# A change to a kernel

A Trainium2 kernel in raw Bass. Each change is traced through the code before it is run; then its result is given, and at the end why.

## The inputs

From the reference program:

~~~python
D_MODEL = 1024
BATCH = 1
SEQ = 256
DEPTH = 2
GRID_W = 64
CTX_LEN = 256
N_HEADS = 8
QK_NOPE = 64
QK_ROPE = 32
V_DIM = 64
Q_RANK = 384
KV_RANK = 256
QK_DIM = QK_NOPE + QK_ROPE
ROPE_BASE = 10000.0
Q_BLOCK = 128
CONV_WIDTH = 512
CONV_K = 3
FOURIER_GROUPS = 4
FOURIER_GROUP_CH = 128
FOURIER_WIDTH = FOURIER_GROUPS * FOURIER_GROUP_CH
N_EXPERTS = 32
TOP_K = 4
F_EXPERT = 256
F_SHARED = 256
ROUTED_SCALE = 2.5
N_BRANCHES = 3
EPS = 1e-6
KV_END = KV_RANK + QK_ROPE
Q_END = KV_END + Q_RANK
CB_END = Q_END + CONV_WIDTH
CC_END = CB_END + CONV_WIDTH
CX_END = CC_END + CONV_WIDTH
FOUR_END = CX_END + FOURIER_WIDTH
PROJ_WIDTH = FOUR_END + N_BRANCHES * D_MODEL
kernel_name = "hybrid_mla_conv_fourier_moe_dit"
_drawn_inputs = setup_inputs
def setup_inputs(seed: int = 0) -> dict:
    key = jax.random.key(seed)
    ks = jax.random.split(key, 29)
    f32 = jnp.float32
    def nrm(k, shape, scale):
        return jax.random.normal(k, shape, f32) * scale
    D, L = D_MODEL, DEPTH
    return {
        "x": nrm(ks[0], (BATCH, SEQ, D), 1.0),
        "c": nrm(ks[1], (BATCH, D), 1.0),
        "ctx": nrm(ks[2], (BATCH, CTX_LEN, D), 1.0),
        "c_ctx": nrm(ks[3], (D,), 1.0),
        "w_ada": nrm(ks[4], (L, D, 6 * D), 0.5 * D ** -0.5),
        "b_ada": nrm(ks[5], (L, 6 * D), 0.02),
        "g_pre_mix": 1.0 + nrm(ks[6], (L, D), 0.02),
        "g_post_mix": 1.0 + nrm(ks[7], (L, D), 0.02),
        "g_pre_ffn": 1.0 + nrm(ks[8], (L, D), 0.02),
        "g_post_ffn": 1.0 + nrm(ks[9], (L, D), 0.02),
        "w_in": nrm(ks[10], (L, D, PROJ_WIDTH), D ** -0.5),
        "b_gate": nrm(ks[11], (L, N_BRANCHES * D), 0.02),
        "g_q": 1.0 + nrm(ks[12], (L, Q_RANK), 0.02),
        "w_uq": nrm(ks[13], (L, Q_RANK, N_HEADS * QK_DIM), Q_RANK ** -0.5),
        "g_kv": 1.0 + nrm(ks[14], (L, KV_RANK), 0.02),
        "w_ukv": nrm(ks[15], (L, KV_RANK, N_HEADS * (QK_NOPE + V_DIM)), KV_RANK ** -0.5),
        "w_mla_out": nrm(ks[16], (L, N_HEADS * V_DIM, D), (N_HEADS * V_DIM) ** -0.5),
        "conv_w": nrm(ks[17], (L, CONV_K, CONV_WIDTH), CONV_K ** -0.5),
        "w_conv_out": nrm(ks[18], (L, CONV_WIDTH, D), CONV_WIDTH ** -0.5),
        "w_four_out": nrm(ks[19], (L, FOURIER_WIDTH, D), FOURIER_WIDTH ** -0.5),
        "w_out": nrm(ks[20], (L, D, D), D ** -0.5),
        "w_router": nrm(ks[21], (L, D, N_EXPERTS), D ** -0.5),
        "b_router": nrm(ks[22], (L, N_EXPERTS), 0.01),
        "w_gate_e": nrm(ks[23], (L, N_EXPERTS, D, F_EXPERT), D ** -0.5),
        "w_up_e": nrm(ks[24], (L, N_EXPERTS, D, F_EXPERT), D ** -0.5),
        "w_down_e": nrm(ks[25], (L, N_EXPERTS, F_EXPERT, D), F_EXPERT ** -0.5),
        "w_gate_s": nrm(ks[26], (L, D, F_SHARED), D ** -0.5),
        "w_up_s": nrm(ks[27], (L, D, F_SHARED), D ** -0.5),
        "w_down_s": nrm(ks[28], (L, F_SHARED, D), F_SHARED ** -0.5),
    }
def setup_inputs(seed=0):
    import zlib
    import numpy as np
    out = dict(_drawn_inputs(seed))
    spreads = {}
    factors = {'g_post_ffn': 4.169, 'b_gate': 3.202, 'g_q': 8.0, 'g_kv': 8.0}
    for name, (base, spread) in spreads.items():
        noise = np.random.default_rng([zlib.crc32(name.encode()), seed]).standard_normal(out[name].shape)
        drawn = base * np.exp(spread * noise) if base else spread * noise
        out[name] = __import__('jax').numpy.asarray(drawn.astype(out[name].dtype))
    for name, factor in factors.items():
        out[name] = (out[name] * factor).astype(out[name].dtype)
    return out
~~~

## The kernel

This version passes the check below. Parts that the changes do not touch are left out, as marked.

~~~python
import numpy as np
import concourse.bass as bass
from concourse import mybir
from concourse.alu_op_type import AluOpType as ALU
from contextlib import ExitStack
DM, DEPTH, GRID_W = 1024, 2, 64
H, NOPE, ROPE, VD = 8, 64, 32, 64
QK = NOPE + ROPE
QR, KVR = 384, 256
CONV = 512
FG, FC = 4, 128
NE, TOPK, FE = 32, 4, 256
ROUTED_SCALE, EPS = 2.5, 1e-6
ROPE_BASE = 10000.0
P = 128
KC = DM // P
NTILE = 4
# ... lines 18 to 22 left out
BANKS = 8
ATT_SCALE = QK ** -0.5
ACTIVE = [NTILE, 2]
CAP = [P, P // 2]
# ... lines 27 to 29 left out
UNROLL = 4
BLOCKS = NE // UNROLL
# ... lines 32 to 50 left out
def attention_steps(l):
    units = attention_units(l)
    last = ACTIVE[l] // 2 - 1
# ... lines 54 to 155 left out
def hybrid_layers(nc, I, C, out):
# ... lines 157 to 160 left out
    def sb(name, shape, dt=f32):
        return ctx.enter_context(nc.sbuf_tensor(name, shape, dt))
    def sb_over(name, shape, first, views):
        with ExitStack() as lent:
            if first:
                lent.enter_context(nc.sbuf_tensor(name + "_skip", [P, first], f32))
            under = [lent.enter_context(nc.sbuf_tensor(n, size, f32r)) for n, size in views]
        return (sb(name, shape), *under)
    def one(name):
        return ctx.enter_context(nc.semaphore(name))
    def by_layer(name):
        return [one(f"{name}_{l}") for l in range(DEPTH)]
    with ctx:
        xres = sb("xres", [P, NTILE, DM])
        hT, h_lo = sb_over("hT", [P, KC, NTILE * P], 0, [("h_lo", [P, KC, NTILE * P])])
        ring, ring_lo = sb_over("ring", [P, SLOTS, 4096], 0, [("ring_lo", [P, SLOTS, 4096])])
        bT, bT_lo = sb_over("bT", [P, 4, 512], 0, [("bT_lo", [P, 4, 512])])
        cT, br_hi = sb_over("cT", [P, 4, 512], 0, [("br_hi", [P, 4, 512])])
        fT, fT_lo = sb_over("fT", [P, 4, 512], 0, [("fT_lo", [P, 4, 512])])
        tmp2 = sb("tmp2", [P, 2, 512])
        qkv, m_lo, qk_lo = sb_over("qkv", [P, 8192], 0, [("m_lo", [P, KC, 512]), ("qk_lo", [P, 4096])])
# ... lines 182 to 264 left out
        cols = lambda a, b: route[:, a:b].rearrange("p (t e) -> p t e", e=NE)
# ... lines 266 to 270 left out
        row_of_item = m_lo[:, 4:8, :].rearrange("p a b -> p (a b)").rearrange("p (n c) -> p n c", c=P)
        id_of_item = oT_lo[:, :, :].rearrange("p a b -> p (a b)").rearrange("p (n c) -> p n c", c=P)
        absent = qkv[:, 512:512 + P]
        oh_tmp = tmp2[:, 0, :].rearrange("p (t k e) -> p t k e", t=NTILE, k=TOPK)
        turn = qkv[:, 640:640 + MAX_ITEMS]
        score_T = tmp2[0:NE, 1, :]
        silu_s = act_s = tmp2
        dn_s = hT[:, 0:4, :].rearrange("p a b -> p (a b)").rearrange("p (k n) -> p k n", k=2)
        diag = [[head[:, 512 * i + P * k:512 * i + P * k + P] for k in range(TOPK)] for i in range(2)]
        late_junk = oT_b[:, 0:DM]
        acc = qkv[:, 0:4096].rearrange("p (t d) -> p t d", t=NTILE)
        hrow = [(probs_b if t < 2 else probsT_b)[:, DM * (t % 2):DM * (t % 2) + DM] for t in range(NTILE)]
        tab = wr[:, :, :].rearrange("p k e -> p (k e)").bitcast(u32)
        row_y = tab[:, 0:P + 1]
        row_g = [head[:, 1536:1537 + P].bitcast(u32), oT_b[:, 512:513 + P].bitcast(u32)]
        item_col, item_expert = tab[0:1, 136:136 + MAX_ITEMS], tab[0:1, 184:184 + MAX_ITEMS]
        wide = [DM, DM // 2]
        xg = [(probs_b if u < 2 else probsT_b)[:, DM * (u % 2):DM * (u % 2) + DM] for u in range(4)]
        xT = [oT_b[:, DM * j:DM * j + DM] for j in range(2)]
        x_hi = [oT_lo[:, 2 * j:2 * j + 2, :].rearrange("p a b -> p (a b)") for j in range(2)]
        x_lo = [h_lo[:, 4 + 2 * j:6 + 2 * j, :].rearrange("p a b -> p (a b)") for j in range(2)]
        pair = lambda w, j: w[:, :, 2 * j:2 * j + 2, :]
        e_hi = m_lo[:, :, :].rearrange("p k (a n) -> p a k n", a=2)
# ... lines 294 to 299 stand in the diff
        dn = [w.rearrange("p (k n) -> p k n", k=2) for w in
              (cT[:, :, :].rearrange("p a b -> p (a b)"), fT[:, :, :].rearrange("p a b -> p (a b)"),
               qkv[:, 4096:6144], qkv[:, 6144:8192])]
        picked = [[part_.rearrange("p (k d) -> p k d", k=2) for part_ in halves] for halves in
# ... lines 304 to 310 left out
        ada_d = [nc.dram_tensor(f"ada_{l}", (2, 6 * DM), f32, kind="Internal").ap() for l in range(DEPTH)]
        grow_d = [nc.dram_tensor(f"grow_{l}", (4, DM), f32, kind="Internal").ap() for l in range(DEPTH)]
        h_rows = scratch("h_rows", lambda l: (P * ACTIVE[l], DM), f32)
        y_rows = scratch("y_rows", lambda l: (P * ACTIVE[l] * TOPK, DM), f32)
        ps = ctx.enter_context(nc.psum_tensor("ps", [P, BANKS * 512], f32))
        psum_full = one("psum_full")
        emptied = {"act": one("emptied_by_act"), "dve": one("emptied_by_dve")}
        x_loaded = [one("x_loaded"), one("ctx_loaded")]
        consts_loaded, out_stored = one("consts_loaded"), one("out_stored")
        slot_loaded = {i: one(f"slot_loaded_{i}") for i in ("0", "0b", "1", "1b", "2", "2b", "3", "3b", "r2")}
        by_buffer = lambda name: [[one(f"{name}_{l}_{u}") for u in range(UNROLL)] for l in range(DEPTH)]
        gu_loaded, dn_loaded = by_buffer("gu_loaded"), by_buffer("dn_loaded")
        x_gathered, y_stored = by_buffer("x_gathered"), by_buffer("y_stored")
        params_loaded = by_layer("params_loaded")
        dft_loaded = one("dft_loaded")
        cond_loaded = one("cond_loaded")
# ... lines 327 to 337 left out
        conv_ready = by_layer("conv_ready")
        kpe_ready = one("kpe_ready")
        qrope_ready = one("qrope_ready")
        max_ready = by_layer("max_ready")
        prob_ready = by_layer("prob_ready")
        h_hi_ready, h_lo_ready = by_layer("h_hi_ready"), by_layer("h_lo_ready")
        w_hi_ready, w_lo_ready = by_layer("w_hi_ready"), by_layer("w_lo_ready")
        br_hi_ready, br_lo_ready = by_layer("br_hi_ready"), by_layer("br_lo_ready")
        v_hi_ready, v_lo_ready = by_layer("v_hi_ready"), by_layer("v_lo_ready")
        merged = by_layer("merged")
        x_updated = by_layer("x_updated")
        mask_ready = one("mask_ready")
        tri_loaded = one("tri_loaded")
        id_ready = one("id_ready")
        needed_ready = one("needed_ready")
        turn_ready = one("turn_ready")
        rows_ready = one("rows_ready")
        now_ready = by_layer("now_ready")
        h_stored = one("h_stored")
        sdn_loaded = one("sdn_loaded")
        acc_full, diag_ready = one("acc_full"), one("diag_ready")
        xt_full = by_layer("xt_full")
        gu_full = by_layer("gu_full")
        gu_part, e_hi_ready, e_lo_ready = one("gu_part"), one("e_hi_ready"), one("e_lo_ready")
        at_full = by_layer("at_full")
        y_full = by_layer("y_full")
        xt_act, xt_dve = by_layer("xt_act"), by_layer("xt_dve")
# ... lines 365 to 371 stand in the diff
        def wait_full(eng, *key):
            eng.wait_ge(psum_full, G.at[key] + 1)
        def wait_emptied(eng, *key):
            owner, n = G.emptied_at[G.at[key]]
            eng.wait_ge(emptied[owner], n)
        def bank(*key):
            b = G.at[key] % BANKS
            return ps[:, 512 * b:512 * b + 512]
        stream = []
        item_at, last_reader, loads, before = {}, [], [], []
# ... lines 382 to 397 left out
        area_lo = {"0": ring_lo[:, 0, :], "1": ring_lo[:, 1, :], "2": qk_lo[:, :], "3": ring_lo[:, 3, :]}
        first_item = []
# ... lines 400 to 405 left out
        for l in range(DEPTH):
            at = lambda w, k0, k1: w.rearrange("(k p) n -> p k n", p=P)[:, :, k0:k1]
            at_h = lambda w, k0, k1: w.rearrange("(p k) n -> p k n", k=KC)[:, :, k0:k1]
            last = ACTIVE[l] - 1
# ... lines 410 to 527 left out
        def _(sp):
            rows_of = lambda a: a.rearrange("(t p) d -> p t d", p=P)
            more = None
            def load_item(n):
                key, _, _, src, at_slot = stream[n]
                for kind, who in before[n]:
                    if kind == "psum":
                        wait_full(sp, *who)
                    elif kind == "piece":
                        wait_summed(sp, who)
                    else:
                        sp.wait_ge(gu_full[0], more * UNROLL + (NE - UNROLL + 1 + who))
                sp.dma_start(slot(*key), src).then_inc(slot_loaded[at_slot], 16)
            for l in range(DEPTH):
                act = ACTIVE[l]
                for n in range(first_item[l] + (3 if l else 0), first_item[l + 1]):
                    load_item(n)
                    m = n - first_item[l]
                    if l == 0 and m < 2:
                        sp.dma_start(xres[:, 2 * m:2 * m + 2, :], rows_of((I["x"][0], I["ctx"][0])[m])).then_inc(x_loaded[m], 16)
                def load_gate_up(u, b, e, first=False):
                    if not first:
                        sp.wait_ge(gu_full[l], 4 * b + u - 3)
                    elif u == 0:
                        wait_full(sp, l, "y", 2, KC - 1)
                    elif u < 3:
                        wait_full(sp, l, "out", act - 1, 1)
                    else:
                        wait_full(sp, l, "sgu", 1, 1)
                    src = lambda w: w[l][bass.ds(e, 1)].rearrange("a (p k) n -> p (a k n)", k=KC)
                    flat = lambda a: gu[u][:, a, :, :].rearrange("p k n -> p (k n)")
                    sp.dma_start(flat(0), src(I["w_gate_e"])).then_inc(gu_loaded[l][u], 16)
                    sp.dma_start(flat(1), src(I["w_up_e"])).then_inc(gu_loaded[l][u], 16)
                def load_down(u, b, e, first=False):
                    if not first:
                        sp.wait_ge(y_full[l], 4 * b + u - 3)
                    elif u < 2:
                        wait_full(sp, l, "y", 2, KC - 1)
                    else:
                        wait_full(sp, l, "h", 2, KC - 1)
                    sp.dma_start(dn[u], I["w_down_e"][l][bass.ds(e, 1)].rearrange("a (k p) n -> p (a k) n", p=P))\
                        .then_inc(dn_loaded[l][u], 16)
# ... lines 570 to 572 left out
                wait_full(sp, l, "out", act - 1, 1)
                sp.dma_start(tri, C["tri"]).then_inc(tri_loaded, 16)
                by_p = lambda w: w.rearrange("(p k) n -> p (k n)", k=KC)
                w = ring[:, SLOTS - 1, :].rearrange("p (a n) -> p a n", a=2)
                sp.dma_start(w[:, 0, :], by_p(I["w_gate_s"][l])).then_inc(shared_loaded, 16)
                sp.dma_start(w[:, 1, :], by_p(I["w_up_s"][l])).then_inc(shared_loaded, 16)
# ... lines 579 to 583 left out
                wait_emptied(sp, l, "items")
                more = sp.value_load(more_u[0:1, 0:1], min_val=0, max_val=4)
                with nc.sync.Fori(1, more + BLOCKS) as b:
                    for u in range(UNROLL):
                        e = sp.value_load(item_expert[:, bass.ds(4 * b + u, 1)], min_val=0, max_val=NE - 1)
                        load_gate_up(u, b, e)
                        load_down(u, b, e)
                sp.dma_start(dn_s, I["w_down_s"][l].rearrange("(k p) n -> p k n", p=P)).then_inc(sdn_loaded, 16)
                if l == 0:
                    for n in range(first_item[1], first_item[1] + 3):
                        load_item(n)
                for u in range(UNROLL):
                    sp.wait_ge(y_stored[l][u], more * 16 + 16 * BLOCKS)
                for t in range(act):
                    for i in range(2):
                        sp.dma_start(picked[t][i], y_rows[l].rearrange("(t p k) d -> t p k d", p=P, k=TOPK)[t][:, 2 * i:2 * i + 2, :])\
                            .then_inc(picked_loaded[t][i], 16)
            for t in range(2):
                sp.wait_ge(x_updated[DEPTH - 1], ACTIVE[DEPTH - 1] + t + 1)
                sp.dma_start(rows_of(out[0])[:, t, :], xres[:, t, :]).then_inc(out_stored, 16)
            sp.wait_ge(out_stored, 32)
        @block.gpsimd
        def _(pool):
# ... lines 607 to 624 left out
            for l in range(DEPTH):
# ... lines 626 to 640 left out
                def load_cols(lc):
                    for n in range(2):
                        pool.wait_ge(row_stored[n], 8 * (len(EARLY) + lc * len(ORDER)))
                    for s in range(2):
                        n_v = 6 if s == 0 or lc == 0 else 2
                        pool.dma_start(raw_col[lc][:, s, 2 - 2 * lc:n_v, :],
                                       ada_d[lc][s, DM * (2 - 2 * lc):DM * n_v].rearrange("(v p k) -> p v k", p=P, k=KC)).then_inc(cols_loaded, 16)
# ... lines 648 to 655 left out
                else:
                    pool.wait_ge(grow_stored, 48)
                    for n in range(2):
                        pool.dma_start(Grow[:, n, 0, :], grow_d[1][n:n + 1, :].to_broadcast([P, DM])).then_inc(grow_loaded, 16)
# ... lines 660 to 679 left out
                more = pool.value_load(more_u[0:1, 0:1], min_val=0, max_val=4)
                split = P // CAP[l]
# ... lines 682 to 696 left out
                    copied((16 * b + 4 * u - 7) if not first else 2 * u + 1)
                    pool.indirect_dma_start(out=xg[u][:, 0:wide[l]], out_offset=None, in_=source,
                                            in_offset=bass.IndirectOffsetOnAxis(ap=now_g[:, u:u + 1], axis=0),
                                            bounds_check=n_g, oob_is_err=False).then_inc(x_gathered[l][u], 16)
# ... lines 701 to 708 stand in the diff
                                            in_=y_e[u % 2][:, 0:wide[l]], in_offset=None,
                                            bounds_check=n_y, oob_is_err=False).then_inc(y_stored[l][u], 16)
                for u in range(UNROLL):
                    gather(u, 0, first=True)
                with nc.gpsimd.Fori(1, more + BLOCKS) as b:
                    for u in range(UNROLL):
                        gather(u, b)
                        store(u, b - 1, 16 * b + 4 * u - 5)
                for u in range(UNROLL):
                    store(u, more + (BLOCKS - 1), more * (4 * UNROLL) + (4 * NE - 7 + 2 * u))
        @block.scalar
        def _(act_e):
# ... lines 721 to 726 left out
            def square_at(l, src, into, width, over):
                act_e.wait_ge(ssq_ready[l], all_squares[l])
                all_squares[l] += 1
                nc.scalar.activation(over[:, 0:width], src, ACT.Square, accum_out=ssq[:, into:into + 1])\
# ... lines 731 to 735 left out
            for l in range(DEPTH):
                act = ACTIVE[l]
                n_tok = P * act
                def take_sums(*key):
                    for lc, c in chunks_after(l, *key):
# ... lines 741 to 745 left out
                        nc.scalar.activation(row, bank("sum", lc, c)[0:S, :], ACT.Copy).then_inc(emptied["act"], 1)
# ... lines 747 to 775 left out
                for k in range(KC):
                    nc.scalar.activation(h_hi[:, k, 0:n_tok], hT[:, k, 0:n_tok], ACT.Copy).then_inc(h_hi_ready[l], 1)
                def split_in(i):
                    if i < len(IN_TILES):
                        if i >= 2:
                            wait_full(act_e, l, *IN_TILES[i - 2])
                        nc.scalar.activation(in_hi(i), in_columns(act_e, l, i), ACT.Copy).then_inc(w_hi_ready[l], 1)
                for t in range(NTILE):
                    wait_full(act_e, l, "kv", t)
                    square(bank(l, "kv", t)[:, 0:KVR], 4 + t, KVR)
                    nc.scalar.activation(kvlat[:, t, :], bank(l, "kv", t)[:, 0:KV_END], ACT.Copy).then_inc(emptied["act"], 1)
                for t in range(act):
# ... lines 788 to 791 left out
                    nc.scalar.activation(qlat[:, t, :], bank(l, "q", t)[:, 0:QR], ACT.Copy).then_inc(emptied["act"], 1)
# ... lines 793 to 808 left out
                for t in range(NTILE):
                    for j in range(2):
# ... lines 811 to 813 left out
                        nc.scalar.activation(vtok[:, t, 4 * j:4 * j + 4, :], src[:, :, NOPE:], ACT.Copy).then_inc(emptied["act"], 1)
                        take_sums("kvup", t, j)
                n = 0
                for f in range(FG):
                    for s in range(act // 2):
                        wait_full(act_e, l, "four1", f, s)
                        nc.scalar.activation(four_ab[n], bank(l, "four1", f, s), ACT.Copy).then_inc(emptied["act"], 1)
# ... lines 821 to 823 left out
                for kind, u in attention_steps(l):
                    h, s = units[u]
                    if kind == "T":
                        wait_full(act_e, l, "qT", h)
                        nc.scalar.activation(headT[0:QK, h % 2, 0, 0:n_tok], bank(l, "qT", h)[0:QK, 0:n_tok],
                                             ACT.Copy).then_inc(emptied["act"], 1)
# ... lines 830 to 839 left out
                    elif kind == "PT":
                        nk = 4 if s == 0 else 2
                        wait_full(act_e, l, "PT", h, s, 1)
                        nc.scalar.activation(probsT[:, u % 2, 0:nk, P:2 * P],
                                             bank(l, "PT", h, s, 1)[:, 0:P * nk].rearrange("p (k q) -> p k q", q=P),
                                             ACT.Copy).then_inc(emptied["act"], 1)
                    else:
                        take_sums("O", h, s)
                def split_gate(n):
                    if n < 3 * KC:
                        if n >= 2:
                            wait_full(act_e, l, "g", *divmod(n - 2, KC))
                        nc.scalar.activation(w_hi[:, n % 2, :, :], gate_columns(act_e, l, n), ACT.Copy).then_inc(w_hi_ready[l], 1)
# ... lines 853 to 855 left out
                def split_branch(n):
# ... lines 857 to 860 left out
                    nc.scalar.activation(v_hi[:, :, :], w, ACT.Copy).then_inc(v_hi_ready[l], 1)
# ... lines 862 to 889 left out
                for j in range(2):
                    wait_arrived(act_e, l, "out", j)
                    for k in range(KC):
                        if j == 0:
                            act_e.wait_ge(merged[l], KC + k + 1)
                            nc.scalar.activation(h_hi[:, k, 0:n_tok], mT[:, k, 0:n_tok], ACT.Copy).then_inc(h_hi_ready[l], 1)
                        w, high, _ = out_weights(l, j, k)
                        nc.scalar.activation(high, w, ACT.Copy).then_inc(w_hi_ready[l], 1)
# ... lines 898 to 912 left out
                nc.scalar.activation(score_T[:, 0:n_tok], bank(l, "rt")[0:NE, 0:n_tok], ACT.Sigmoid).then_inc(emptied["act"], 1)
# ... lines 914 to 921 left out
                def split_pairs(u, b, n=None):
                    act_e.wait_ge(gu_loaded[0][u], 32 * b + 32)
                    for j in range(4):
                        if n is None or n >= 1:
                            if j < 3:
                                act_e.wait_ge(gu_part, 12 * b + (3 * u + j - 2))
                            else:
                                act_e.wait_ge(gu_full[0], 4 * b + u)
                        nc.scalar.activation(pair(e_hi, j), pair(gu[u], j), ACT.Copy).then_inc(e_hi_ready, 1)
                for f in range(2):
# ... lines 932 to 934 left out
                    wait_full(act_e, l, "sgu", f, 0)
                    nc.scalar.activation(silu_s[:, f, 0:n_tok], bank(l, "sgu", f, 0)[:, 0:n_tok], ACT.Silu).then_inc(emptied["act"], 1)
                wait_emptied(act_e, l, "items")
                more = nc.scalar.value_load(more_u[0:1, 0:1], min_val=0, max_val=4)
                half = wide[l] // 2
                fw = CAP[l] * 2
                def take_x(u, b, n=None):
                    act_e.wait_ge(xt_full[l], 4 * b + u + 1)
                    if n is None or n >= 2:
                        act_e.wait_ge(gu_full[l], 4 * b + u - 1)
                    if l == 0:
                        nc.scalar.activation(x_hi[u % 2], ps[:, 1024:2048], ACT.Copy).then_inc(xt_act[l], 1)
                        return
                    nc.scalar.activation(xT[u % 2][:, 0:half], ps[:, 1024:1024 + half], ACT.Copy).then_inc(xt_act[l], 1)
                def silus(u, b, n=None):
                    act_e.wait_ge(gu_full[l], 4 * b + u + 1)
                    if n is None or n >= 2:
                        act_e.wait_ge(a_ready[l], 4 * b + u - 1)
                    nc.scalar.activation(silu_e[u % 2][:, 0:fw], ps[:, 512 * (u % 2):512 * (u % 2) + fw], ACT.Silu)\
                        .then_inc(silu_ready[l], 1)
                def take_y(u, b, n=None):
# ... lines 956 to 979 stand in the diff
                        if n >= 1:
                            silus(n - 1, 0, n - 1)
                        if n >= 2:
                            take_y(n - 2, 0, n - 2)
                    with nc.scalar.Fori(1, more + BLOCKS) as b:
                        for u in range(UNROLL):
                            take_x(u, b)
# ... lines 987 to 993 stand in the diff
                    square_at(l, acc_of_tile(t) if t in by_product[l] else acc[:, t, :], t, DM, late_junk)
                    root_at(l, t, t + 1)
                def next_square(t):
                    act_e.wait_ge(x_updated[l], act + t + 1)
                    act_e.wait_ge(ssq_ready[l], all_squares[l])
                    square_at(l + 1, xres[:, t, :], t, DM, late_junk)
# ... lines 1000 to 1014 left out
        def _(pe):
# ... lines 1016 to 1030 left out
            for l in range(DEPTH):
# ... lines 1032 to 1103 left out
                for t in range(act):
                    dst = group(l, "q", t)
                    w = arrived(l, "q")
                    chain(dst[:, 0:QR], [(hT[:, k, tile(t)], w[:, k, :]) for k in range(KC)]).then_inc(psum_full, 1)
                    sum_chunks("q", t)
                for i, (name, f) in enumerate(IN_TILES):
                    dst = group(l, name, f)
                    pe.wait_ge(w_lo_ready[l], i + 1)
                    for k in range(KC):
                        if i == 0:
                            pe.wait_ge(h_lo_ready[l], k + 1)
                        hi, lo = in_hi(i)[:, k, :], in_lo(l, i)[:, k, :]
# ... lines 1116 to 1206 left out
                for b in range(3):
                    for dc in range(KC):
# ... lines 1209 to 1211 left out
                        for k in range(KC):
                            hi, lo = w_hi[:, n % 2, k, :], gate_lo(l, n)[:, k, :]
# ... lines 1214 to 1219 left out
                        for c in range(4):
                            if dc == 0:
                                pe.wait_ge(br_lo_ready[l], 4 * b + c + 1)
                            hi, lo = v_hi[:, c, :], v_lo[:, c, :]
# ... lines 1224 to 1228 left out
                for t in range(act):
                    for j in range(2):
                        dst = group(l, "out", t, j)
                        for k in range(KC):
# ... lines 1233 to 1237 left out
                            hi, lo = h_hi[:, k, tile(t)], m_lo[:, k, tile(t)]
# ... lines 1239 to 1260 left out
                def shared_in(f, a):
# ... lines 1262 to 1264 left out
                    chain(dst[:, 0:n_tok], [(w[:, a, k, P * f:P * f + P], hT[:, k, 0:n_tok]) for k in range(KC)]).then_inc(psum_full, 1)
# ... lines 1266 to 1297 left out
                wait_emptied(pe, l, "sgu", 1, 0)
                wait_emptied(pe, l, "sgu", 1, 1)
                more = nc.tensor.value_load(more_u[0:1, 0:1], min_val=0, max_val=4)
                narrow = CAP[l] < P
# ... lines 1302 to 1310 left out
                def gate_up(u, b):
                    o = 512 * (u % 2)
                    if not narrow:
                        pe.wait_ge(xt_dve[l], 4 * b + u + 1)
                        for k in range(KC):
                            if k % 2 == 0:
                                pe.wait_ge(e_lo_ready, 16 * b + (4 * u + k // 2 + 1))
                            hi, lo = x_hi[u % 2][:, tile(k)], x_lo[u % 2][:, tile(k)]
                            nc.tensor.matmul(ps[:, o:o + 512], hi, e_hi[:, :, k, :], start=k == 0, stop=False)
                            nc.tensor.matmul(ps[:, o:o + 512], hi, gu_lo[u][:, :, k, :], start=False, stop=False)
                            ins = nc.tensor.matmul(ps[:, o:o + 512], lo, e_hi[:, :, k, :], start=False, stop=k == KC - 1)
                            if k % 2 and k < KC - 1:
                                ins.then_inc(gu_part, 1)
                        ins.then_inc(gu_full[l], 1)
# ... lines 1325 to 1329 left out
                    for k in range(KC):
                        xk = x[:, P * (k % 4) + 64 * (k // 4):P * (k % 4) + 64 * (k // 4) + 64]
                        for f in range(2):
                            w = gu[u][:, :, k, P * f:P * f + P]
                            ins = nc.tensor.matmul(ps[64 * f:64 * f + 64, o:o + 256], xk, w, start=k == 0,
                                                   stop=k == KC - 1, skip_group_check=True)
                    ins.then_inc(gu_full[l], 1)
                def transpose_a(u, b, n=None):
                    pe.wait_ge(a_ready[l], 4 * b + u + 1)
                    if n is None or n >= 1:
                        pe.wait_ge(at_ready[l], 4 * b + u)
                    for f in range(1 if narrow else 2):
                        ins = nc.tensor.transpose(ps[:, 2048 + P * f:2048 + P * f + P], a_e[u % 2][:, tile(f)], ident[:, :])
                    ins.then_inc(at_full[l], 1)
                def down(u, b, n=None):
                    pe.wait_ge(at_ready[l], 4 * b + u + 1)
# ... lines 1346 to 1359 stand in the diff
                    ins.then_inc(y_full[l], 1)
                for n in range(UNROLL):
                    transpose_x(n, 0, n)
                    if n >= 2:
# ... lines 1364 to 1368 left out
                with nc.tensor.Fori(1, more + BLOCKS) as b:
                    for u in range(UNROLL):
# ... lines 1371 to 1374 left out
                last = more + (BLOCKS - 1)
                transpose_a(2, last)
                gate_up(3, last)
                down(2, last)
                transpose_a(3, last)
                down(3, last)
                pe.wait_ge(sdn_loaded, 16 * (l + 1))
# ... lines 1382 to 1389 stand in the diff
                    if t in by_sum[l]:
                        ins.then_inc(acc_full, 1)
                for i, t in enumerate(by_product[l]):
                    pe.wait_ge(diag_ready, (len(by_product[0]) * l + i + 1) * TOPK)
# ... lines 1394 to 1401 left out
        def _(dve):
# ... lines 1403 to 1409 left out
            for l in range(DEPTH):
# ... lines 1411 to 1506 left out
                def split_in(i):
                    if i < len(IN_TILES):
                        w = in_columns(dve, l, i)
                        dve.wait_ge(w_hi_ready[l], i + 1)
                        V.tensor_tensor(in_lo(l, i), w, in_hi(i).bitcast(f32), ALU.subtract).then_inc(w_lo_ready[l], 1)
# ... lines 1512 to 1647 left out
                def split_branch(n):
# ... lines 1649 to 1651 left out
                    V.tensor_tensor(v_lo[:, :, :], w, v_hi[:, :, :].bitcast(f32), ALU.subtract).then_inc(v_lo_ready[l], 1)
                    if dc == 0:
                        for c in range(4):
                            dve.wait_ge(br_hi_ready[l], 4 * b + c + 1)
                            V.tensor_tensor((oT_lo, bT_lo, fT_lo)[b][:, c, 0:n_tok], (oT, bT, fT)[b][:, c, 0:n_tok],
                                            br_hi[:, c, 0:n_tok].bitcast(f32), ALU.subtract).then_inc(br_lo_ready[l], 1)
# ... lines 1658 to 1680 left out
                for j in range(2):
                    wait_arrived(dve, l, "out", j)
                    for k in range(KC):
# ... lines 1684 to 1689 left out
                        V.tensor_tensor(low, w, high.bitcast(f32), ALU.subtract).then_inc(w_lo_ready[l], 1)
# ... lines 1691 to 1781 left out
                def activate_shared(f):
                    wait_full(dve, l, "sgu", f, 1)
                    wait_emptied(dve, l, "sgu", f, 0)
                    V.tensor_tensor(act_s[:, f, 0:n_tok], bank(l, "sgu", f, 1)[:, 0:n_tok], silu_s[:, f, 0:n_tok], ALU.mult)\
# ... lines 1786 to 1790 left out
                def split_pairs(u, b):
                    for j in range(4):
                        dve.wait_ge(e_hi_ready, 16 * b + (4 * u + j + 1))
                        V.tensor_tensor(pair(gu_lo[u], j), pair(gu[u], j), pair(e_hi, j).bitcast(f32), ALU.subtract).then_inc(e_lo_ready, 1)
# ... lines 1795 to 1798 left out
                more = V.value_load(more_u[0:1, 0:1], min_val=0, max_val=4)
                half = wide[l] // 2
                fw = CAP[l] * 2
                def take_x(u, b, n=None):
                    if l == 0:
                        dve.wait_ge(xt_act[l], 4 * b + u + 1)
                        V.tensor_tensor(x_lo[u % 2], ps[:, 1024:2048], x_hi[u % 2].bitcast(f32), ALU.subtract).then_inc(xt_dve[l], 1)
                        return
                    dve.wait_ge(xt_full[l], 4 * b + u + 1)
                    if n is None or n >= 2:
                        dve.wait_ge(gu_full[l], 4 * b + u - 1)
                    V.tensor_copy(xT[u % 2][:, half:2 * half], ps[:, 1536:1536 + half]).then_inc(xt_dve[l], 1)
                def take_aT(u, b, n=None):
# ... lines 1812 to 1838 stand in the diff
                    with nc.vector.Fori(1, more + BLOCKS) as b:
# ... lines 1840 to 1850 stand in the diff
                        if n >= 2:
# ... lines 1852 to 1870 stand in the diff
                def combine(t):
                    wait_acc(dve, l, t)
                    for k in range(TOPK):
                        dve.wait_ge(picked_loaded[t][k // 2], 16 * (l + 1))
# ... lines 1875 to 1879 left out
                def add_experts(t):
                    mean_square(1, [(t, t + 1, DM)])
# ... lines 1882 to 1950 left out
~~~

## The check

Each version is built for the chip and then run in the instruction-level simulator with its race detector on. The run must end, and the outputs must be finite and agree with the reference within bounds. A version can fail by a data race, a semaphore race, a deadlock, NaN or inf, wrong values, a read of memory that it has not written, or a refusal by the build. The simulator fills memory that was never written with NaN and refuses most reads of bytes that still belong to an earlier tile. The race detector takes semaphore waits and drains, with what follows from them, as order. Queue order serves between TensorE's matmuls and transposes, except in the row-tile case below; on another engine it does not order a compute instruction's write after an earlier compute instruction's read, whatever the distance. It also counts as data races, when nothing orders them, two engines on one PSUM bank and 32-partition quadrant, reads included; two matmuls from different row tiles of one tiling mode into one bank and quadrant; and two Pool instructions in which different Q7 cores both read or both write the same 16 partitions, the cores being counted from each operand's start partition. A wait on an engine's compute instruction covers its earlier compute instructions. Most reads of SBUF or PSUM bytes last written under another tensor's name are refused, padding included.

## Change 1, to the kernel above

~~~diff
--- before.py
+++ after.py
@@ -294,6 +294,11 @@
         silu_e = [head[:, 256 * j:256 * j + 256] for j in range(2)]
         a_e = [head[:, 512 + 256 * j:768 + 256 * j] for j in range(2)]
         aT_e = [head[:, 1024 + 256 * j:1280 + 256 * j] for j in range(2)]
+        aT_hi, aT_lo = ([h_lo[:, 2 + i, 256 * j:256 * j + 256] for j in range(2)] for i in range(2))
+        d_hi = h_lo[:, 0:2, :]
+        d_lo = [w.rearrange("p (k n) -> p k n", k=2)[:, :, 0:512] for w in
+                (br_hi[:, :, :].rearrange("p a b -> p (a b)"), fT_lo[:, :, :].rearrange("p a b -> p (a b)"),
+                 qk_lo[:, 0:2048], qk_lo[:, 2048:4096])]
         y_e = [bT[:, 2 * j:2 * j + 2, :].rearrange("p a b -> p (a b)") for j in range(2)]
         gu = [ring[:, u, :].rearrange("p (a k n) -> p a k n", a=2, k=KC) for u in range(UNROLL)]
         gu_lo = [ring_lo[:, u, :].rearrange("p (a k n) -> p a k n", a=2, k=KC) for u in range(UNROLL)]
@@ -365,7 +370,8 @@
         silu_ready = by_layer("silu_ready")
         a_ready = by_layer("a_ready")
         at_ready = by_layer("at_ready")
-        y_act, y_dve = by_layer("y_act"), by_layer("y_dve")
+        y_act = by_layer("y_act")
+        at_taken, at_hi_ready, d_hi_ready, d_lo_ready = one("at_taken"), one("at_hi_ready"), one("d_hi_ready"), one("d_lo_ready")
         picked_loaded = [[one(f"picked_loaded_{t}_{i}") for i in range(2)] for t in range(NTILE)]
         combined = one("combined")
         held_set, dve_step = one("held_set"), one("dve_step")
@@ -701,8 +707,6 @@
                 def store(u, b, copies):
                     n = column(u, b)
                     pool.wait_ge(y_act[l], 4 * b + u + 1)
-                    if l == 0:
-                        pool.wait_ge(y_dve[l], 4 * b + u + 1)
                     nc.gpsimd.tensor_copy(now_y[:, u:u + 1], row_y[:, bass.ds(n, 1)]).then_inc(now_ready[l], 1)
                     copied(copies)
                     pool.indirect_dma_start(out=target, out_offset=bass.IndirectOffsetOnAxis(ap=now_y[:, u:u + 1], axis=0),
@@ -956,24 +960,44 @@
                     act_e.wait_ge(y_full[l], 4 * b + u + 1)
                     if n is None or n >= 2:
                         act_e.wait_ge(y_stored[l][(u - 2) % 4], 16 * b + (16 if u >= 2 else 0))
-                    nc.scalar.activation(y_e[u % 2][:, 0:512], ps[:, 3072:3584], ACT.Copy).then_inc(y_act[l], 1)
+                    width = DM if l == 0 else 512
+                    nc.scalar.activation(y_e[u % 2][:, 0:width], ps[:, 3072:3072 + width], ACT.Copy).then_inc(y_act[l], 1)
+                def take_aT_high(u, b):
+                    act_e.wait_ge(at_taken, 4 * b + u + 1)
+                    nc.scalar.activation(aT_hi[u % 2], aT_e[u % 2], ACT.Copy).then_inc(at_hi_ready, 1)
+                def split_down(u, b):
+                    act_e.wait_ge(dn_loaded[0][u], 16 * b + 16)
+                    nc.scalar.activation(d_hi, dn[u][:, :, 0:512], ACT.Copy).then_inc(d_hi_ready, 1)
                 last = more + (BLOCKS - 1)
                 if l == 0:
                     for n in range(UNROLL):
                         take_x(n, 0, n)
+                        if n == 2:
+                            wait_full(act_e, l, "sgu", 1, 1)
+                        if n >= 2:
+                            take_aT_high(n - 2, 0)
                         if n >= 3:
                             take_y(n - 3, 0, n - 3)
+                        if n >= 2:
+                            split_down(n - 2, 0)
                         if n >= 1:
                             split_pairs(n, 0, n)
                             silus(n - 1, 0, n - 1)
                     with nc.scalar.Fori(1, more + BLOCKS) as b:
                         for u in range(UNROLL):
                             take_x(u, b)
+                            take_aT_high((u - 2) % 4, b - (u < 2))
                             take_y((u - 3) % 4, b - (u < 3))
+                            split_down((u - 2) % 4, b - (u < 2))
                             split_pairs(u, b)
                             silus((u - 1) % 4, b - (u < 1))
+                    take_aT_high(2, last)
                     take_y(1, last)
+                    split_down(2, last)
                     silus(3, last)
+                    take_aT_high(3, last)
+                    take_y(2, last)
+                    split_down(3, last)
                 else:
                     for n in range(UNROLL):
                         take_x(n, 0, n)
@@ -987,7 +1011,7 @@
                             silus((u - 1) % 4, b - (u < 1))
                             take_y((u - 2) % 4, b - (u < 2))
                     silus(3, last)
-                take_y(2, last)
+                    take_y(2, last)
                 take_y(3, last)
                 def add_square(t):
                     wait_combined(act_e, l, t)
@@ -1346,14 +1370,19 @@
                     pe.wait_ge(dn_loaded[l][u], 16 * b + 16)
                     if n is None or n >= 1:
                         pe.wait_ge(y_act[l], 4 * b + u)
-                        if not narrow:
-                            pe.wait_ge(y_dve[l], 4 * b + u)
+                    if not narrow:
+                        for f in range(2):
+                            nc.tensor.matmul(ps[:, 3584:4096], aT_e[u % 2][:, tile(f)], dn[u][:, f, 512:1024], start=f == 0, stop=f == 1)
+                        pe.wait_ge(d_lo_ready, 4 * b + u + 1)
+                        for f in range(2):
+                            hi, lo = aT_hi[u % 2][:, tile(f)], aT_lo[u % 2][:, tile(f)]
+                            nc.tensor.matmul(ps[:, 3072:3584], hi, d_hi[:, f, :], start=f == 0, stop=False)
+                            nc.tensor.matmul(ps[:, 3072:3584], hi, d_lo[u][:, f, :], start=False, stop=False)
+                            ins = nc.tensor.matmul(ps[:, 3072:3584], lo, d_hi[:, f, :], start=False, stop=f == 1)
+                        ins.then_inc(y_full[l], 1)
+                        return
                     for f in range(2):
                         for c in range(2):
-                            if not narrow:
-                                ins = nc.tensor.matmul(ps[:, 3072 + 512 * c:3584 + 512 * c], aT_e[u % 2][:, tile(f)],
-                                                       dn[u][:, f, 512 * c:512 * c + 512], start=f == 0, stop=f == 1)
-                            else:
                                 ins = nc.tensor.matmul(ps[64 * c:64 * c + 64, 3072:3584], aT_e[u % 2][:, 64 * f:64 * f + 64],
                                                        dn[u][:, f, 512 * c:512 * c + 512], start=f == 0, stop=f == 1,
                                                        skip_group_check=True)
@@ -1382,8 +1411,6 @@
                 for t in by_sum[l] + by_product[l]:
                     if t == act - 1:
                         pe.wait_ge(y_act[l], more * UNROLL + NE)
-                        if not narrow:
-                            pe.wait_ge(y_dve[l], more * UNROLL + NE)
                     for hf in range(2):
                         ins = chain(acc_of_tile(t)[:, 512 * hf:512 * hf + 512],
                                     [(act_s[:, f, tile(t)], dn_s[:, f, 512 * hf:512 * hf + 512]) for f in range(2)])
@@ -1812,27 +1839,29 @@
                     dve.wait_ge(at_full[l], 4 * b + u + 1)
                     if n is None or n >= 2:
                         dve.wait_ge(y_full[l], 4 * b + u - 1)
-                    V.tensor_copy(aT_e[u % 2][:, 0:fw], ps[:, 2048:2048 + fw]).then_inc(at_ready[l], 1)
+                    ins = V.tensor_copy(aT_e[u % 2][:, 0:fw], ps[:, 2048:2048 + fw])
+                    ins.then_inc(at_ready[1] if l else at_taken, 1)
+                def take_aT_low(u, b):
+                    dve.wait_ge(at_hi_ready, 4 * b + u + 1)
+                    V.tensor_tensor(aT_lo[u % 2], aT_e[u % 2], aT_hi[u % 2].bitcast(f32), ALU.subtract).then_inc(at_ready[0], 1)
+                def split_down(u, b):
+                    dve.wait_ge(d_hi_ready, 4 * b + u + 1)
+                    V.tensor_tensor(d_lo[u], dn[u][:, :, 0:512], d_hi.bitcast(f32), ALU.subtract).then_inc(d_lo_ready, 1)
                 def activate(u, b, n=None):
                     dve.wait_ge(silu_ready[l], 4 * b + u + 1)
                     if n is None or n >= 2:
                         dve.wait_ge(at_full[l], 4 * b + u - 1)
                     o = 512 * (u % 2) + fw
                     V.tensor_tensor(a_e[u % 2][:, 0:fw], ps[:, o:o + fw], silu_e[u % 2][:, 0:fw], ALU.mult).then_inc(a_ready[l], 1)
-                def take_y(u, b, n=None):
-                    if CAP[l] == P:
-                        dve.wait_ge(y_full[l], 4 * b + u + 1)
-                        if n is None or n >= 2:
-                            dve.wait_ge(y_stored[l][(u - 2) % 4], 16 * b + (16 if u >= 2 else 0))
-                        V.tensor_copy(y_e[u % 2][:, 512:1024], ps[:, 3584:4096]).then_inc(y_dve[l], 1)
                 last = more + (BLOCKS - 1)
                 if l == 0:
                     for n in range(UNROLL):
                         if n >= 2:
                             take_aT(n - 2, 0, n - 2)
                         take_x(n, 0, n)
-                        if n >= 3:
-                            take_y(n - 3, 0, n - 3)
+                        if n >= 2:
+                            take_aT_low(n - 2, 0)
+                            split_down(n - 2, 0)
                         if n >= 1:
                             split_pairs(n, 0)
                             activate(n - 1, 0, n - 1)
@@ -1840,11 +1869,13 @@
                         for u in range(UNROLL):
                             take_aT((u - 2) % 4, b - (u < 2))
                             take_x(u, b)
-                            take_y((u - 3) % 4, b - (u < 3))
+                            take_aT_low((u - 2) % 4, b - (u < 2))
+                            split_down((u - 2) % 4, b - (u < 2))
                             split_pairs(u, b)
                             activate((u - 1) % 4, b - (u < 1))
                     take_aT(2, last)
-                    take_y(1, last)
+                    take_aT_low(2, last)
+                    split_down(2, last)
                 else:
                     for n in range(UNROLL):
                         take_x(n, 0, n)
@@ -1852,19 +1883,17 @@
                             take_aT(n - 2, 0, n - 2)
                         if n >= 1:
                             activate(n - 1, 0, n - 1)
-                        if n >= 2:
-                            take_y(n - 2, 0, n - 2)
                     with nc.vector.Fori(1, more + BLOCKS) as b:
                         for u in range(UNROLL):
                             take_x(u, b)
                             take_aT((u - 2) % 4, b - (u < 2))
                             activate((u - 1) % 4, b - (u < 1))
-                            take_y((u - 2) % 4, b - (u < 2))
                     take_aT(2, last)
                 activate(3, last)
-                take_y(2, last)
                 take_aT(3, last)
-                take_y(3, last)
+                if l == 0:
+                    take_aT_low(3, last)
+                    split_down(3, last)
                 for i, t in enumerate(by_product[l]):
                     for k in range(TOPK):
                         V.tensor_scalar(diag[i][k], ident[:, :], pick_w[:, t, k:k + 1], None, ALU.mult).then_inc(diag_ready, 1)
~~~

### Trace

1. Hunks in order.
- Names: `aT_hi`, `aT_lo` on `h_lo[:, 2..3]`, `d_hi` on `h_lo[:, 0:2]`, `d_lo` on `br_hi`, `fT_lo`, `qk_lo`.
- Semaphores: `y_dve` goes; `at_taken`, `at_hi_ready`, `d_hi_ready`, `d_lo_ready` come.
- Pool `store`: the `y_dve` wait goes.
- ACT: `take_y` copies 1024 columns in layer 0 (banks 6 and 7); `take_aT_high` and `split_down` are added to prologue, loop and tail; `take_y(2, last)` moves into each branch.
- PE `down`: bank 7 in plain f32, bank 6 as three f32r products; the `y_dve` waits go, also before the shared chain.
- DVE: `take_aT` signals `at_taken` in layer 0; `take_aT_low` and `split_down` are added, `take_y` removed.

2. Shapes. `h_lo` is [P, 8, 512]. `d_hi` is [P, 2, 512] and `dn[u][:, :, 0:512]` is [P, 2, 512]: equal. `aT_hi[j]` is 256 columns, as is `aT_e[j]`; `fw` is 256 in layer 0. Each product writes one 512-column bank. A VectorE subtract here takes both inputs from SBUF, starting at partition 0, so the quadrant warning does not apply.

3. Does `d_lo[u]` hit foreign bytes? `br_hi` lies over `cT`, which is `dn[0]`; `fT_lo` lies over `fT`, `dn[1]`. In `qkv` the views are laid out as `m_lo` (4096 columns) then `qk_lo`, so `qk_lo[:, 0:2048]` is `qkv[:, 4096:6144]`, `dn[2]`, and the rest is `dn[3]`. The subtract is thus in place on columns 0:512 of each k, element on element. PE's f32 half reads columns 512:1024, still written under the `dn` name. The next load of `dn[u]` waits on `y_full`, which follows the `d_lo_ready` wait in `down`. In place is sound.

4. Is the single `d_hi` overwritten while PE reads it? In ACT's loop `take_y((u - 3) % 4, ...)` precedes `split_down((u - 2) % 4, ...)`. For item 5, `take_y` of item 4 waits `y_full >= 5`, so down(4) has finished reading. In the tail `take_y(1)`, `split_down(2)`, then `take_y(2)`, `split_down(3)`. In the prologue, n=2 has item 0 with no predecessor, n=3 takes y 0 first. DVE's read of the preceding `d_hi` is before `d_lo_ready`, which is before that `y_full`. Ordered.

5. `aT_hi[u % 2]`: item 4 overwrites item 2's. `take_aT` for item 4 waits `y_full >= 3`, then raises `at_taken` to 5, which ACT awaits. DVE's old read came earlier on its way to `at_ready`. `aT_lo` follows `at_hi_ready`. Both ordered.

6. Do the counts and waits close in the tail? With last=7 (more=0), items 30 and 31: ACT does high(30), y(29), split(30), silu(31), high(31), y(30), split(31), y(31). DVE does take(30), low(30), split(30), activate(31), take(31), low(31), split(31). PE does transpose_a(30), gate_up(31), down(30), transpose_a(31), down(31). down(30) needs split(30) from both, which stands behind high(30), low(30) and y(29) and needs the load of its `dn`. split(31) needs y(30), given by down(30). No cycle. The middle PE loop lines are left out.

7. Banks 6 and 7. down(n) waits `y_act >= 4b+u`, and the one ACT copy covers both banks. The store waits `y_act` alone, which now covers all 1024 columns. Removed `y_dve` waits guarded only the removed DVE copy. Closed.

8. First write into `h_lo[:, 0:4]`: these bytes are `hT[:, 0:4]`, read as `hT` by the shared gate/up chains. ACT does `wait_full(act_e, l, "sgu", 1, 1)` at n=2 before the first high copy, and DVE's low copy follows `at_hi_ready`. The beginning is guarded. `x_lo` occupies `h_lo[:, 4:8]`, disjoint.

9. And the end? Another owner of those bytes is `dn_s = hT[:, 0:4, :]`, [P, 2, 1024], covering all 2048 columns that `d_hi`, `aT_hi` and `aT_lo` now share. Its writer is SP: directly after the loop comes `sp.dma_start(dn_s, I["w_down_s"][l]...)`, with no wait between. The last waits of SP's loop, at b=last=7, u=3, are `gu_full >= 4*7+3-3 = 28` and `y_full >= 28`. So items 0 to 27 are down; items 28 to 31 are not covered.

10. Follow item 28 to 31. ACT's `split_down` of item 29 writes `h_lo[:, 0:2]` after `y_full >= 29`; PE's down(29) reads it; then 30 and 31, `aT_hi` and `aT_lo` likewise. SP's load of `dn_s` may start at `y_full` 28. None of these accesses waits on `sdn_loaded`; only PE does, after `down(3, last)`: `pe.wait_ge(sdn_loaded, 16 * (l + 1))`. Items 30 and 31 do not feed anything SP waits for before issuing. split(31) also needs `dn_loaded[0][3]` at 16*7+16, the load SP issued just ahead of `dn_s`; that gives no order with `dn_s`, since the Trainium skill's page "DMA: Bandwidth & Descriptors" says DMAs through one engine or queue are not ordered, and a completion semaphore of the first says nothing of the second. So the DMA write and the ACT, DVE and PE accesses to the same bytes are unordered in both directions. In the passing code those bytes were idle from the last `sgu` chain, hence the missing wait was harmless.

11. Consequences beyond the race: the later split writes would destroy shared down weights, or the load would corrupt `d_hi`; values or a foreign-name read could follow. These lie at the same spot. Layer 1 does not use the new buffers, so the overlap is in layer 0.

12. Weighing: the work inside the loops is ordered by the new semaphores. The one fault found is the `dn_s` load in layer 0's tail, unordered on every schedule against `d_hi`, `aT_hi` and `aT_lo` of the last four items. The race detector should be first to report it; the foreign-name refusal and wrong values rank behind. The forecast is a data race in SBUF.

Verdict before the run: it fails with a data race (chance of passing: 4 in 100).

### Result

The version read memory that it had not written, or went out of bounds.

~~~text
RuntimeError: Attempt to read data for sbuf tensor h_lo (id: 7) accessed memory that's potentially conflicting with
  - hT (line 162, 
~~~

## Trying a fix

Steps 9 and 10 found it: the cut message's `h_lo` (id 7) is the name being read, and `hT` (line 162) the name under which `dn_s` is loaded. SP needs a wait for all `more * UNROLL + NE` counts of `y_full` in layer 0.

~~~diff
--- before.py
+++ after.py
@@ -595,4 +595,6 @@
                         load_gate_up(u, b, e)
                         load_down(u, b, e)
+                if l == 0:
+                    sp.wait_ge(y_full[0], more * UNROLL + NE)
                 sp.dma_start(dn_s, I["w_down_s"][l].rearrange("(k p) n -> p k n", p=P)).then_inc(sdn_loaded, 16)
                 if l == 0:
~~~

The last `y_full` follows every read of `d_hi`, `aT_hi` and `aT_lo` by PE, and through `d_lo_ready` and `at_ready` the ACT and DVE accesses too. PE asks for `sdn_loaded` only after `down(3, last)`, so no cycle arises; the loads for layer 1 merely start later. The count matches the one used with `y_act`. The remaining risk is a second fault in left-out lines, chiefly PE's loop order or another user of the new buffers. Chance of passing: 86 in 100.

The patched version passed the check.

The run confirms that the wait ends the refusal and that nothing else fails the check; the patched version was not run on a chip. It cures the fault: `dn_s` lands only after the last `down` matmul of layer 0. It gives up the overlap of that load, and of the three layer 1 loads behind it, with the last down stages. Issuing those three before the new wait is another possible order, not tried here.

## Why change 1 failed

The rule that decides is the check's own: most reads of bytes last written under another name are refused. The load writes `dn_s` as `hT`, and the last down stages read `d_hi`, `aT_hi` and `aT_lo` as `h_lo`. The reading instruction is likely a `down` matmul or the DVE subtract.

In the kernel before the change those bytes had no accesses as `h_lo` during the expert loop, so the early load met nobody.

A chip would be harmed (not run): nothing orders the DMA with these accesses, so operands can turn into shared weights, or a late split can overwrite the weights.

The trace in hindsight. Steps 9 and 10 found the cause, and their counts (28 and 28 against items 28 to 31) hold on a recount. The false step is 12: "The race detector should be first to report it; the foreign-name refusal and wrong values rank behind". Step 11 had already named the foreign-name read, but the ranking took a data race as first without checking which rule is met at the read itself.

The printed code showed two names over one area: `sb_over("hT", ..., [("h_lo", ...)])`. The load is free from `y_full` 28, while several down stages remain, so a load that lands between a write of these buffers and their read as `h_lo` was a possible course. The result shows that refusal reported; it does not show that no race exists. The wrong values of step 11 are the same fault, and the patched version removes it.

To carry over. When a change puts loop buffers into an area that a later DMA fills through another tensor name, count the DMA's last waits against the last items that still read or write those buffers. If the load can land between a write of the buffer and its read, weigh the refusal for a foreign name as well as the data race.
